# A change to a kernel

A Trainium2 kernel in Tile for eight cores. Each change is traced through the code before it is run; then its result is given, and at the end why.

## The inputs

From the reference program:

~~~python
D_MODEL = 1024
BATCH = 1
SEQ = 512
DEPTH = 1
PLE_DIM = 256
EPS = 1e-6
N_HEADS_MLA = 8
QK_NOPE_DIM = 64
QK_ROPE_DIM = 32
QK_HEAD_DIM = QK_NOPE_DIM + QK_ROPE_DIM
V_HEAD_DIM = 64
Q_LORA_RANK = 768
KV_LORA_RANK = 256
MLA_WIDTH = N_HEADS_MLA * V_HEAD_DIM
ROPE_BASE = 10000.0
Q_BLOCK = 128
HYENA_WIDTH = 512
FILTER_EMB_DIM = 33
FILTER_ORDER = 64
DECAY_TARGET = 1e-2
FAST_DECAY_PCT = 0.3
SLOW_DECAY_PCT = 1.5
MIX_WIDTH = MLA_WIDTH + HYENA_WIDTH
IN_PROJ_WIDTH = Q_LORA_RANK + KV_LORA_RANK + QK_ROPE_DIM + 3 * HYENA_WIDTH
D_FF = 2816
kernel_name = "hybrid_mla_hyena_convffn_ple_block"
_first_inputs = setup_float32
_narrow_inputs = setup_float32
~~~

## The kernel

This version passes the check below. Parts that the changes do not touch are left out, as marked.

~~~python
import math
from contextlib import ExitStack
import numpy as np
import ml_dtypes
import concourse.bass as bass
from concourse import mybir
BF = mybir.dt.bfloat16
F32 = mybir.dt.float32
HF = mybir.dt.float16
AF = mybir.ActivationFunctionType
OP = mybir.AluOpType
AX = mybir.AxisListType
MT = [(0, 128), (128, 128), (256, 96)]
GROUPS = [list(range(8))]
EPS = 1e-6
CORES = ("core_a", "core_b", "hbm")
def input_shard_spec():
    return {
        "p": (None, None, CORES, None),
        "w_uq": (None, None, CORES),
        "w_ukv": (None, None, CORES),
        "w_down": (None, CORES, None),
        "hyena_bias": (None, CORES),
    }
# ... lines 25 to 40 left out
    fb = np.linspace(1e-4, 15, 16, dtype=f32)
# ... lines 42 to 55 left out
def kernel(tc, ins, outs):
    nc = tc.nc
    V, S, G, T, Q = nc.vector, nc.scalar, nc.gpsimd, nc.tensor, nc.sync
    ds = bass.ds
    cf_np, dft_np, dfk_np, z_np, dec_np = _consts()
    cf_d = nc.inline_tensor(cf_np, name="cf_const")
    dft_d = nc.inline_tensor(dft_np, name="dft_const")
    dfk_d = nc.inline_tensor(dfk_np, name="dfk_const")
    z_d = nc.inline_tensor(z_np, name="z_const")
    dec_d = nc.inline_tensor(dec_np, name="dec_const")
    id_d = nc.inline_tensor(np.eye(128).astype(ml_dtypes.bfloat16), name="id_const")
    pid = Q.partition_id()
    with ExitStack() as es:
        sb = es.enter_context(tc.sbuf_pool(name="sb", bufs=1))
        pp = es.enter_context(tc.psum_pool(name="pp", bufs=1))
        ET = mybir.EngineType
        es.enter_context(tc.manual_schedule(engines={ET.PE, ET.Activation, ET.SP, ET.DVE, ET.Pool}))
        nps = [0]
        def ps(shape, dt=F32, tag="mm", bufs=6):
            nps[0] += 1
            return pp.tile(shape, dt, name=f"ps{nps[0]}", tag=tag, bufs=bufs)
        def pss(shape, dt=F32):
            return ps(shape, dt, tag="px", bufs=1)
        def st(shape, dt, name, tag=None, bufs=1):
            return sb.tile(shape, dt, name=name, tag=tag or name, bufs=bufs)
        def after(a, b, sync=True):
            tc.add_manual_dep(a.ins, b.ins.name, mybir.DependencyInfo(
                mybir.DependencyClass.Sync if sync else mybir.DependencyClass.NoSync, mybir.DependencyReason.DATA), reason="order")
# ... lines 84 to 86 left out
        warm_ps = ps([128, 512], tag="warm", bufs=1)
        def warm(n, cols=512):
            for _ in range(n):
                T.matmul(warm_ps[:, 0:cols], wm[:, 0:128], wm[:, 0:cols], start=True, stop=True)
        fst = st([128, 3, 64], BF, "fst")
        fwbd = st([128, 3, 128], F32, "fwbd")
        G.memset(fst[:, 0], 0.0)
        G.memset(fwbd[:], 0.0)
        ident = st([128, 128], BF, "ident")
        S.dma_start(out=ident[:], in_=id_d[:])
        for h in range(2):
            S.dma_start(out=fst[64 * h:64 * h + 33, 0], in_=ins["filt_w1"][0])
        fbr = st([4, 128], BF, "fbr")
        for j, nm in enumerate(["filt_b1", "filt_b2", "filt_b3", "filt_freq"]):
            G.dma_start(out=fbr[j:j + 1].rearrange("a (h b) -> a h b", h=2), in_=ins[nm][:, :].unsqueeze(1).broadcast_to([1, 2, 64]))
        for j in range(1, 3):
            for h in range(2):
# ... lines 104 to 108 left out
        ind = st([128, 2], BF, "ind")
# ... lines 110 to 112 left out
        ones_b = st([128, 128], BF, "ones_b")
# ... lines 114 to 117 left out
        ones_f = st([128, 128], F32, "ones_f")
# ... lines 119 to 123 left out
        W = ins["w_in"][0].rearrange("(t p) d -> p t d", p=128)
        xd = ins["x"][0].rearrange("(t p) d -> p t d", p=128)
        rmix = st([8, 128], BF, "rmix")
        Q.dma_start(out=rmix[:], in_=ins["norm_mix"][0].rearrange("(a b) -> a b", b=128))
        x_sb = st([128, 4, 1024], BF, "x_sb", tag="A8")
        w0 = st([128, 8, 128], BF, "w0")
        Q.dma_start(out=w0[:, :, 0:96], in_=W[:, :, ds(pid * 96, 96)])
        Q.dma_start(out=w0[:, :, 96:128], in_=W[:, :, ds(pid * 32 + 768, 32)])
        zT = st([128, 256], F32, "zT")
        for i in range(4):
            Q.dma_start(out=x_sb[:, i], in_=xd[:, i])
        gcb = st([128, 1], BF, "gcb")
        Q.dma_start(out=gcb[0:96], in_=ins["q_norm"][0][ds(pid * 96, 96)].rearrange("(a b) -> a b", b=1))
        Q.dma_start(out=gcb[96:128], in_=ins["kv_norm"][0][ds(pid * 32, 32)].rearrange("(a b) -> a b", b=1))
        wh = st([128, 8, 192], BF, "wh")
        for j in range(3):
            Q.dma_start(out=wh[:, :, 64 * j:64 * j + 64], in_=W[:, :, ds(pid * 64 + (1056 + 512 * j), 64)])
        Q.dma_start(out=zT[:], in_=z_d[:])
        wkp = st([128, 8, 32], BF, "wkp")
        Q.dma_start(out=wkp[:], in_=W[:, :, 1024:1056])
        grow = st([1, 192], BF, "grow")
        Q.dma_start(out=grow[:, 0:96], in_=ins["qk_norm_q"][:, :])
        Q.dma_start(out=grow[:, 96:192], in_=ins["qk_norm_k"][:, :])
        crow = st([4, 192], BF, "crow")
        Q.dma_start(out=crow[0:3].rearrange("a (j b) -> a j b", j=3),
                    in_=ins["short_conv_w"][0].rearrange("a (j b) -> a j b", j=3)[:, :, ds(pid * 64, 64)])
        Q.dma_start(out=crow[3:4].rearrange("a (j b) -> a j b", j=3),
                    in_=ins["short_conv_b"].rearrange("a (j b) -> a j b", j=3)[:, :, ds(pid * 64, 64)])
        frow = st([4, 2, 352], BF, "frow")
        Q.dma_start(out=frow[0:3], in_=ins["ffn_conv_w"][0].rearrange("a (j b) -> a j b", j=2)[:, :, ds(pid * 352, 352)])
        Q.dma_start(out=frow[3:4], in_=ins["ffn_conv_b"].rearrange("a (j b) -> a j b", j=2)[:, :, ds(pid * 352, 352)])
        cf = st([128, 256], F32, "cf")
        Q.dma_start(out=cf[:], in_=cf_d[:])
        wuq = st([96, 8, 96], BF, "wuq")
        Q.dma_start(out=wuq[:], in_=ins["w_uq"][0].rearrange("(r p) n -> p r n", p=96))
        wukv = st([128, 8, 128], BF, "wukv")
        Q.dma_start(out=wukv[96:128], in_=ins["w_ukv"][0].rearrange("(r p) n -> p r n", p=32))
# ... lines 161 to 174 left out
        U_ = ins["w_up"][0].rearrange("(t p) d -> p t d", p=128)
        def load(out, in_, dep=None):
            d = Q.dma_start(out=out, in_=in_)
            if dep is not None:
                after(d, dep)
        def loads_mid(dep):
            fo = ins["filt_w_out"][0].rearrange("p (j c) -> p j c", j=2)[:, :, ds(pid * 64, 64)]
            for h in range(2):
                load(fwo[64 * h:64 * h + 64, h].rearrange("p (j c) -> p j c", j=2), fo, dep)
            load(hb[:], ins["hyena_bias"][:, :])
            load(dec[:].rearrange("p a b c -> p (a b) c"), dec_d[:].rearrange("p a b c -> p (a b) c")[:, :, ds(pid * 64, 64)])
            for i in range(4):
                load(dfk[:, i], dfk_d[:, i])
            for i in range(4):
                load(dft[:, i], dft_d[:, i])
            load(rows[0:8, 0:64], ins["out_norm_hyena"][0].rearrange("(a b) -> a b", b=64))
            load(rows[0:8, 64:128], ins["out_norm_attn"][0].rearrange("(a b) -> a b", b=64))
            load(rows[8:16, :], ins["norm_ffn"][0].rearrange("(a b) -> a b", b=128))
            load(xblk[:], ins["x"][0][ds(pid * 64, 64), :])
            wo_a = ins["w_out"][0][0:512].rearrange("(r p) n -> p r n", p=64)
            wo_h = ins["w_out"][0][512:1024].rearrange("(r p) n -> p r n", p=64)
            for j in range(4):
                load(wout[64:128, 2 * j:2 * j + 2], wo_a[:, 2 * j:2 * j + 2])
                load(wout[0:64, 2 * j:2 * j + 2], wo_h[:, 2 * j:2 * j + 2])
            for j in range(2):
                load(wup[:, 0, 4 * j:4 * j + 4], U_[:, 4 * j:4 * j + 4, ds(pid * 352, 352)])
        def loads_late1(dep):
            for j in range(2):
                load(wup[:, 1, 4 * j:4 * j + 4], U_[:, 4 * j:4 * j + 4, ds(pid * 352 + 2816, 352)], dep)
            load(pblk[:], ins["p"][0, 0])
            load(prow[:], ins["ple_norm"][:, :])
            load(wple[:], ins["w_ple"][0].rearrange("(t p) n -> p t n", p=128))
        def loads_late2(dep):
            load(wdn[:, 0:2], ins["w_down"][0][0:256].rearrange("(t p) n -> p t n", p=128), dep)
            load(wdn[0:96, 2], ins["w_down"][0][256:352])
        nr = [0]
        def rsqrt(out, x, shape):
            nr[0] += 1
            k = nr[0]
            I32 = mybir.dt.int32
            ti = st(shape, I32, f"rsi{k}")
            yi = st(shape, I32, f"rsy{k}")
            tf = st(shape, F32, f"rst{k}")
            y = yi[:].bitcast(F32)
            ops = [lambda: V.tensor_scalar(ti[:], x.bitcast(I32), 1, None, op0=OP.logical_shift_right),
                   lambda: V.tensor_scalar(yi[:], ti[:], -1.0, float(0x5F3759DF), op0=OP.mult, op1=OP.add)]
            for it in range(2):
                o = out if it == 1 else y
                ops += [lambda: V.scalar_tensor_tensor(tf[:], y, -0.5, y, op0=OP.mult, op1=OP.mult),
                        lambda: V.tensor_tensor(tf[:], tf[:], x, op=OP.mult),
                        lambda o=o: V.scalar_tensor_tensor(o, tf[:], 1.5, y, op0=OP.add, op1=OP.mult)]
            return ops
        def weave(*lists):
            for k in range(max(len(l) for l in lists)):
                for l in lists:
                    if k < len(l):
                        l[k]()
        def conv3(out, dg, src):
            T.matmul(out(0, 512), dg(1), src(0, 512), start=True, stop=False)
            T.matmul(out(1, 512), dg(0), src(0, 511), start=False, stop=False)
            T.matmul(out(0, 511), dg(2), src(1, 512), start=False, stop=True)
        MAGIC = 12582912.0
        INV2PI = 1.0 / (2.0 * math.pi)
        hcur = [zT]
        fsc = st([128, 4], F32, "fsc")
        h3 = st([128, 256], BF, "h3")
        ftt = [st([128, 256], F32, f"ftt{j}", tag="ftt", bufs=2) for j in range(3)]
        ftm = [st([128, 256], F32, f"ftm{j}", tag="ftm", bufs=1) for j in range(3)]
        fh = [st([128, 256], F32, f"fh{j}") for j in range(2)]
        def filt_a(j):
            pf = ps([128, 256])
            T.matmul(pf[:], fwbd[:, j], hcur[0][:], start=True, stop=True)
            S.activation(ftt[j][:], pf[:], AF.Identity, scale=fsc[:, 3:4], bias=fsc[:, j:j + 1])
        def filt_b(j):
            V.tensor_scalar(ftm[j][:], ftt[j][:], MAGIC, MAGIC, op0=OP.add, op1=OP.subtract)
            V.tensor_tensor(ftt[j][:], ftt[j][:], ftm[j][:], op=OP.subtract)
        def filt_c(j):
            o = fh[j] if j < 2 else h3
            S.activation(o[:], ftt[j][:], AF.Sin, scale=2.0 * math.pi * (1 - 2e-7))
            hcur[0] = o
        ssx = st([128, 4], F32, "ssx")
        junk = st([128, 1024], BF, "junk", tag="f2k", bufs=8)
        def sq_x(i):
            S.activation(junk[:], x_sb[:, i], AF.Square, accum_out=ssx[:, i:i + 1])
        gmix = st([128, 8], F32, "gmix")
        gcf = st([128, 1], F32, "gcf")
        w0h = st([128, 8, 128], HF, "w0h")
        xT = st([128, 8, 512], BF, "xT")
        c_sb = st([128, 2, 256], HF, "c_sb")
        csq = st([128, 2, 256], BF, "csq")
        stt = st([128, 4, 2], F32, "stt")
        ident_f = st([128, 128], F32, "ident_f")
        warm(8)
        pr = pss([128, 8], BF)
        T.transpose(pr[:], rmix[:], ident[0:8, 0:8])
        V.tensor_copy(gmix[:], pr[:])
        V.tensor_copy(ident_f[:], ident[:])
        identh = st([128, 128], HF, "identh")
        V.tensor_copy(identh[:], ident[:])
        warm(2)
        pts, pcs = {}, {}
        def x_tr(i):
            pts[i] = ps([128, 8, 128], BF)
            for c in range(8):
                T.transpose(pts[i][:, c], x_sb[:, i, 128 * c:128 * c + 128], ident[:])
            V.tensor_copy(xT[:, 0:4, 128 * i:128 * i + 128], pts[i][:, 0:4])
            S.activation(xT[:, 4:8, 128 * i:128 * i + 128], pts[i][:, 4:8], AF.Copy)
        def x_mm(i):
            h = i // 2
            if i % 2 == 0:
                pcs[h] = ps([128, 2, 128])
            for c in range(8):
                T.matmul(pcs[h][:, i % 2], w0h[:, c], xT[:, c, 128 * i:128 * i + 128], start=(c == 0), stop=(c == 7))
            if i % 2:
                V.tensor_scalar(c_sb[:, h], pcs[h][:].rearrange("p a b -> p (a b)"), gcf[:], None, op0=OP.mult)
                S.activation(csq[:, h], pcs[h][:].rearrange("p a b -> p (a b)"), AF.Square)
        for hf in range(2):
            G.tensor_tensor(w0h[:, 4 * hf:4 * hf + 4], w0[:, 4 * hf:4 * hf + 4],
                            gmix[:, 4 * hf:4 * hf + 4].unsqueeze(2).broadcast_to([128, 4, 128]), op=OP.mult)
        sq_x(0)
        x_tr(0)
        x_tr(1)
        x_tr(2)
        x_mm(0)
        V.tensor_copy(gcf[:], gcb[:])
        x_mm(1)
        x_tr(3)
        x_mm(2)
        x_mm(3)
        warm(1)
        pst = pss([128, 4, 2])
        for i in range(4):
            T.matmul(pst[:, i], csq[:, i // 2, 128 * (i % 2):128 * (i % 2) + 128], ind[:], start=True, stop=True)
        V.tensor_copy(stt[:], pst[:])
        c_all = [st([128, 8, 256], HF, f"c_all{h}") for h in range(2)]
        st_all = st([128, 8, 8], F32, "st_all")
        whh = st([128, 8, 192], HF, "whh")
        wkph = st([128, 8, 32], HF, "wkph")
        sx = st([128, 4], F32, "sx")
        rx = st([128, 4], F32, "rx")
        dgx = st([128, 4, 128], F32, "dgx")
        sxe = st([128, 4], F32, "sxe")
        gqk = st([128, 192], F32, "gqk")
        cpar = st([128, 2, 4], F32, "cpar")
        rC = st([128, 2, 4, 32], F32, "rC")
        rS = st([128, 2, 4, 32], F32, "rS")
        gkk = st([128, 64], F32, "gkk")
        dgh = st([128, 2, 3, 128], BF, "dgh")
        rbc = st([128, 512], F32, "rbc", tag="f2k", bufs=8)
        with tc.collective(replica_groups=GROUPS, shared_outs=[c_all[0][:], c_all[1][:], st_all[:]], sems=3) as cc:
# ... lines 325 to 329 left out
            for h in range(2):
                G.tensor_copy(fwbd[64 * h:64 * h + 64, :, 64 * h:64 * h + 64], fst[64 * h:64 * h + 64])
            pfb = pss([128, 4], BF)
            T.transpose(pfb[:], fbr[:], ident[0:4, 0:4])
            fb = st([128, 4], F32, "fb")
            V.tensor_copy(fb[:], pfb[:])
            for i in range(1, 4):
                sq_x(i)
            for c in range(8):
                V.tensor_scalar(whh[:, c, 0:128], wh[:, c, 0:128], gmix[:, c:c + 1], None, op0=OP.mult)
                if c == 0:
                    V.tensor_scalar(fsc[:, 3:4], fb[:, 3:4], INV2PI, None, op0=OP.mult)
                if c == 3:
                    V.tensor_scalar(fsc[:, 0:3], fb[:, 0:3], fsc[:, 3:4], None, op0=OP.mult)
            V.tensor_tensor(wkph[:], wkp[:], gmix[:].unsqueeze(2).broadcast_to([128, 8, 32]), op=OP.mult)
            G.tensor_tensor(whh[:, :, 128:192], wh[:, :, 128:192], gmix[:].unsqueeze(2).broadcast_to([128, 8, 64]), op=OP.mult)
            filt_a(0)
            ph1 = ps([128, 512])
            for c in range(8):
                T.matmul(ph1[:], whh[:, c, 0:128], xT[:, c], start=(c == 0), stop=(c == 7))
            pg = pss([128, 192])
            T.matmul(pg[:], ones_b[0:1, :], grow[:], start=True, stop=True)
            S.activation(gqk[:], pg[:], AF.Copy)
            pr3 = pss([128, 2, 4], BF)
            T.transpose(pr3[:, 0], crow[:, 0:128], ident[0:4, 0:4])
            T.transpose(pr3[:, 1], crow[:, 64:192], ident[0:4, 0:4])
            V.tensor_copy(cpar[:], pr3[:])
            ph2 = ps([128, 512])
            for c in range(8):
                T.matmul(ph2[64:128], whh[:, c, 128:192], xT[:, c], start=(c == 0), stop=(c == 7))
            pkp = pss([128, 4, 32])
            for i in range(4):
                for c in range(8):
                    T.matmul(pkp[:, i], xT[:, c, 128 * i:128 * i + 128], wkph[:, c], start=(c == 0), stop=(c == 7))
            filt_b(0)
            filt_c(0)
            V.tensor_scalar(sx[:], ssx[:], 1.0 / 1024, EPS, op0=OP.mult, op1=OP.add)
            kp = st([128, 4, 32], F32, "kp")
            S.activation(kp[:], pkp[:], AF.Copy)
            skq = st([128, 4, 32], F32, "skq")
            S.activation(skq[:], pkp[:], AF.Square)
            weave(rsqrt(rx[:], sx[:], [128, 4]), [lambda: V.tensor_scalar(sxe[:], sx[:], EPS, None, op0=OP.mult)])
            for i in range(4):
                V.tensor_scalar(dgx[:, i], ident_f[:], rx[:, i:i + 1], None, op0=OP.mult)
            rope = cf[:].rearrange("p (i f) -> p i f", i=4)
            for a in (1, 0):
                gpe = gqk[:, 96 * a + 64:96 * a + 96]
                bq = lambda g, n: g.unsqueeze(1).broadcast_to([128, 4, n])
                G.tensor_tensor(rC[:, a], rope[:, :, 0:32], bq(gpe, 32), op=OP.mult)
                G.tensor_tensor(rS[:, a, :, 0:16], rope[:, :, 32:48], bq(gpe[:, 16:32], 16), op=OP.mult)
                G.tensor_tensor(rS[:, a, :, 16:32], rope[:, :, 48:64], bq(gpe[:, 0:16], 16), op=OP.mult)
            G.tensor_tensor(gkk[:], gqk[:, 0:64], gqk[:, 96:160], op=OP.mult)
            cc.wait_inc(s0, i0, acquire=[c_all[0][:]])
            cc.wait_inc(s1, i1, acquire=[c_all[1][:]])
            cc.wait_inc(s2, i2, acquire=[st_all[:]])
        def rope_of(E, dst, src, a, nm):
            kra = st([128, 4, 32], F32, f"ra{nm}")
            krb = st([128, 4, 32], F32, f"rb{nm}")
            E.tensor_tensor(kra[:], src, rC[:, a], op=OP.mult)
            E.tensor_tensor(krb[:, :, 0:16], src[:, :, 16:32], rS[:, a, :, 0:16], op=OP.mult)
            E.tensor_tensor(krb[:, :, 16:32], src[:, :, 0:16], rS[:, a, :, 16:32], op=OP.mult)
            E.tensor_tensor(dst, kra[:], krb[:], op=OP.add)
        fpar = st([128, 6, 4], F32, "fpar")
        dgf = st([128, 6, 3, 128], BF, "dgf")
        def dgf_make(m):
            cn = MT[m][1]
            for j in (m, m + 3):
                for k in range(3):
                    G.tensor_scalar(dgf[0:cn, j, k], ident[0:cn], fpar[0:cn, j, k:k + 1], None, op0=OP.mult)
        pkv = ps([128, 4, 128])
        pq = ps([128, 4, 96])
        for i in range(4):
            o = 128 * (i % 2)
            for r in range(8):
                T.matmul(pkv[:, i], c_all[i // 2][96:128, r, o:o + 128], wukv[96:128, r], start=(r == 0), stop=(r == 7))
        filt_a(1)
        for i in range(4):
# ... lines 407 to 409 left out
        pbc = pss([128, 512])
        for i in range(4):
            T.matmul(pbc[:, 128 * i:128 * i + 128], ones_f[:], dgx[:, i], start=True, stop=True)
        warm(3)
        sqk = st([128, 4, 64], F32, "sqk")
        sqq = st([128, 4, 96], F32, "sqq")
        S.activation(sqk[:], pkv[:, :, 0:64], AF.Square)
        S.activation(rbc[:], pbc[:], AF.Copy)
# ... lines 418 to 420 left out
        skp = st([128, 4], F32, "skp")
        rx2 = st([128, 4], F32, "rx2")
        ms = st([128, 4, 2], F32, "ms")
        mkv = st([128, 4], F32, "mkv")
        al = st([128, 4], F32, "al")
        mq = st([128, 4], F32, "mq")
        tm0 = st([128, 4], F32, "tm0")
        rxm = st([128, 4], F32, "rxm")
        s3 = st([128, 2, 4], F32, "s3")
        nk = st([128, 4], F32, "nk")
        akn = st([128, 4], F32, "akn")
        akp = st([128, 4], F32, "akp")
        nq = st([128, 4], F32, "nq")
        rqs = st([128, 4], F32, "rqs")
        qk = st([128, 2, 4, 96], HF, "qk")
        vt = st([128, 4, 64], HF, "vt")
        bc = lambda a, n: a.unsqueeze(2).broadcast_to([128, 4, n])
        V.tensor_reduce(ms[:], st_all[:].rearrange("p r (i k) -> p i k r", k=2), axis=AX.X, op=OP.add)
        V.tensor_reduce(skp[:], skq[:], axis=AX.X, op=OP.add)
        V.scalar_tensor_tensor(mkv[:], ms[:, :, 1], 1.0 / 256, sxe[:], op0=OP.mult, op1=OP.add)
        weave(rsqrt(al[:], mkv[:], [128, 4]), [
            lambda: V.tensor_tensor(rx2[:], rx[:], rx[:], op=OP.mult),
            lambda: V.scalar_tensor_tensor(mq[:], ms[:, :, 0], 1.0 / 768, sxe[:], op0=OP.mult, op1=OP.add),
            lambda: V.tensor_tensor(skp[:], skp[:], rx2[:], op=OP.mult),
            lambda: V.tensor_scalar(mq[:], mq[:], EPS, None, op0=OP.mult),
            lambda: V.tensor_scalar(skp[:], skp[:], 1.0 / 96, EPS, op0=OP.mult, op1=OP.add),
            lambda: filt_b(1),
            lambda: V.tensor_tensor(tm0[:], skp[:], mkv[:], op=OP.mult)])
        filt_c(1)
        V.tensor_reduce(s3[:, 1], sqk[:], axis=AX.X, op=OP.add)
        V.tensor_tensor(rxm[:], rx[:], al[:], op=OP.mult)
        V.scalar_tensor_tensor(nk[:], s3[:, 1], 1.0 / 96, tm0[:], op0=OP.mult, op1=OP.add)
        V.tensor_tensor(rxm[:], rxm[:], mkv[:], op=OP.mult)
        raq = st([128, 4, 32], F32, "raq")
        rbq = st([128, 4, 32], F32, "rbq")
        qpe = pq[:, :, 64:96]
        weave(rsqrt(akn[:], nk[:], [128, 4]), [
            lambda: V.tensor_tensor(qk[:, 0, :, 0:64], pq[:, :, 0:64], gkk[:].unsqueeze(1).broadcast_to([128, 4, 64]), op=OP.mult),
            lambda: V.tensor_tensor(raq[:], qpe, rC[:, 0], op=OP.mult),
            lambda: V.tensor_tensor(rbq[:, :, 0:16], qpe[:, :, 16:32], rS[:, 0, :, 0:16], op=OP.mult),
            lambda: V.tensor_tensor(rbq[:, :, 16:32], qpe[:, :, 0:16], rS[:, 0, :, 16:32], op=OP.mult)])
        filt_a(2)
        for i in range(4):
            S.activation(vt[:, i], pkv[:, i, 64:128], AF.Copy, scale=al[:, i:i + 1])
        V.tensor_tensor(qk[:, 0, :, 64:96], raq[:], rbq[:], op=OP.add)
# ... lines 466 to 468 left out
        u1 = st([128, 512], BF, "u1", tag="b1k", bufs=6)
        u2 = st([128, 512], BF, "u2", tag="b1k", bufs=6)
        qkT = st([96, 2, 512], HF, "qkT")
        filt_b(2)
        filt_c(2)
        S.preload_act_table_set("natural_log_exp_and_others")
        V.tensor_tensor(u1[:], ph1[:], rbc[:], op=OP.mult)
        V.tensor_tensor(u2[64:128], ph2[64:128], rbc[64:128], op=OP.mult)
        pt = [ps([96, 512], HF) for a in range(2)]
        for a in (0, 1):
            for i in range(4):
                T.transpose(pt[a][:, 128 * i:128 * i + 128], qk[:, a, i], identh[:])
        V.tensor_copy(qkT[:, 0], pt[0][:])
        S.activation(qkT[:, 1], pt[1][:], AF.Copy)
        V.tensor_reduce(s3[:, 0], sqq[:], axis=AX.X, op=OP.add)
        V.scalar_tensor_tensor(nq[:], s3[:, 0], 1.0 / 96, mq[:], op0=OP.mult, op1=OP.add)
        S.activation(rqs[:], nq[:], AF.Ln)
        S.activation(rqs[:], rqs[:], AF.Exp, scale=-0.5, bias=sclt[:])
        for j in range(2):
            for k in range(3):
                V.tensor_scalar(dgh[:, j, k], ident[:], cpar[:, j, k:k + 1], None, op0=OP.mult)
# ... lines 490 to 494 left out
        PT = st([128, 4, 512], HF, "PT")
        ymix = st([128, 512], BF, "ymix")
        pS = []
        def s_mm(i):
            p_ = ps([128, 512])
            T.matmul(p_[:], qkT[:, 0, 128 * i:128 * i + 128], qkT[:, 1], start=True, stop=True)
            pS.append(p_)
        def s_max(i):
            V.reduce_max(mx[:, i:i + 1], pS[i][:], axis=AX.X)
        def s_exp(i):
            V.tensor_scalar(nm[:, i:i + 1], mx[:, i:i + 1], rqs[:, i:i + 1], -1.0, op0=OP.mult, op1=OP.mult)
            S.activation(pe_[:, i], pS[i][:], AF.Exp, scale=rqs[:, i:i + 1], bias=nm[:, i:i + 1], accum_out=sm[:, i:i + 1])
        def p_norm(i):
            V.reciprocal(rs[:, i:i + 1], sm[:, i:i + 1])
            V.tensor_scalar(pe_[:, i], pe_[:, i], rs[:, i:i + 1], None, op0=OP.mult)
        def p_tr(i):
            pt = ps([128, 4, 128], HF)
            for j in range(4):
                T.transpose(pt[:, j], pe_[:, i, 128 * j:128 * j + 128], identh[:])
            return pt
        def p_ev(i, pt):
            if i % 2 == 0:
                V.tensor_copy(PT[:, :, 128 * i:128 * i + 128], pt[:])
            else:
                S.activation(PT[:, :, 128 * i:128 * i + 128], pt[:], AF.Copy)
        def p_pv(i):
            for j in range(4):
                T.matmul(pat[64:128, 128 * i:128 * i + 128], vt[:, j], PT[:, j, 128 * i:128 * i + 128], start=(j == 0), stop=(j == 3))
        for i in range(4):
            s_mm(i)
        pv1 = ps([128, 512])
        conv3(lambda a, b: pv1[:, a:b], lambda k: dgh[:, 0, k], lambda a, b: u1[:, a:b])
        pv2 = ps([128, 512])
        conv3(lambda a, b: pv2[64:128, a:b], lambda k: dgh[64:128, 1, k, 64:128], lambda a, b: u2[64:128, a:b])
# ... lines 529 to 531 left out
        vh = st([128, 512], F32, "vh", tag="f2k", bufs=8)
        S.activation(vh[64:128], pv2[64:128], AF.Identity, bias=cpar[64:128, 1, 3:4])
        pr4 = pss([128, 6, 4], BF)
        for gu in range(2):
            for m, (c0, cn) in enumerate(MT):
                T.transpose(pr4[0:cn, gu * 3 + m], frow[:, gu, c0:c0 + cn], ident[0:4, 0:4])
# ... lines 538 to 544 left out
        uu = st([128, 512], BF, "uu", tag="b1k", bufs=6)
        V.scalar_tensor_tensor(uu[64:128], pv1[64:128], cpar[64:128, 0, 3:4], vh[64:128], op0=OP.add, op1=OP.mult)
# ... lines 547 to 558 left out
        for m, (c0, cn) in enumerate(MT):
            V.tensor_copy(fpar[0:cn, m:6:3], pr4[0:cn, m:6:3])
        dgf_make(0)
# ... lines 562 to 604 left out
        py = ps([64, 512])
# ... lines 606 to 640 left out
        for hf in range(2):
            V.tensor_tensor(yn[:, 4 * hf:4 * hf + 4], yg[:, 4 * hf:4 * hf + 4], rn[:].unsqueeze(1).broadcast_to([128, 4, 64]), op=OP.mult)
        for hf in range(2):
# ... lines 644 to 647 left out
        for hf in range(2):
# ... lines 649 to 750 left out
        incs, pds = [], {}
        def down(c, ms):
            if 0 in ms:
                pds[c] = ps([128, 512])
            for m in ms:
                cn = MT[m][1]
                T.matmul(pds[c][:], wdn[0:cn, m, 128 * c:128 * c + 128], act[0:cn, m], start=(m == 0), stop=(m == 2))
        with tc.collective(replica_groups=GROUPS, shared_outs=[d[:] for d in dn], sems=4) as cc:
            def down_out(c):
                dst = part[:, c // 2, :, c % 2]
                pd = pds[c]
                if c % 2 == 0:
                    V.tensor_copy(dst, pd[:].rearrange("p (s t) -> p s t", s=8))
                else:
                    S.activation(dst, pd[:].rearrange("p (s t) -> p s t", s=8), AF.Copy)
                    k = c // 2
                    incs.append(cc.remote_dma_broadcast_einops(
                        dn[k][:].rearrange("p r a t -> p r (a t)"), part[:, k].rearrange("p s a t -> p s (a t)"),
                        remote_sem=cc.sems[k], rearrange="R p S f -> S p R f"))
# ... lines 770 to 785 left out
        def dn_sum(k):
            for r in range(8):
                T.matmul(px[:, 2 * k:2 * k + 2], ident[:], dn[k][:, r], start=False, stop=(r == 7), skip_group_check=True)
            V.tensor_copy(x2[:, 2 * k:2 * k + 2], px[:, 2 * k:2 * k + 2])
        def gate(k):
            for c in (2 * k, 2 * k + 1):
                for hf in range(2):
                    T.matmul(pgt[64 * hf:64 * hf + 64], x2[:, c], wgt[:, c, 512 * hf:512 * hf + 512], start=(c == 0), stop=(c == 7))
                hf = c // 4
                T.matmul(pxt[64 * hf:64 * hf + 64, 128 * (c % 4):128 * (c % 4) + 128], x2[:, c], ident[:], start=True, stop=True)
# ... lines 796 to 817 left out
        for hf in range(2):
            Q.dma_start(out=od[hf], in_=fin[64 * hf:64 * hf + 64])
~~~

## The check

Each version is built for the chip and then run in the instruction-level simulator with its race detector on. The run must end, and the outputs must be finite and agree with the reference within bounds. A version can fail by a data race, a semaphore race, a deadlock, NaN or inf, wrong values, a read of memory that it has not written, or a refusal by the build. The simulator fills memory that was never written with NaN and refuses most reads of bytes that still belong to an earlier tile. Tile gives a tile its slot at its first write; tiles of one tag take their slots in the order in which the code first writes them, while other ready work may be reordered; a deadlock over slots is found when the kernel is built.

## Change 1, to the kernel above

~~~diff
--- before.py
+++ after.py
@@ -94,11 +94,16 @@
         G.memset(fwbd[:], 0.0)
         ident = st([128, 128], BF, "ident")
         S.dma_start(out=ident[:], in_=id_d[:])
-        for h in range(2):
-            S.dma_start(out=fst[64 * h:64 * h + 33, 0], in_=ins["filt_w1"][0])
         fbr = st([4, 128], BF, "fbr")
         for j, nm in enumerate(["filt_b1", "filt_b2", "filt_b3", "filt_freq"]):
             G.dma_start(out=fbr[j:j + 1].rearrange("a (h b) -> a h b", h=2), in_=ins[nm][:, :].unsqueeze(1).broadcast_to([1, 2, 64]))
+        grow = st([1, 192], BF, "grow")
+        G.dma_start(out=grow[:, 0:96], in_=ins["qk_norm_q"][:, :])
+        G.dma_start(out=grow[:, 96:192], in_=ins["qk_norm_k"][:, :])
+        zT = st([128, 256], F32, "zT")
+        for h in range(2):
+            S.dma_start(out=fst[64 * h:64 * h + 33, 0], in_=ins["filt_w1"][0])
+        S.dma_start(out=zT[:], in_=z_d[:])
         for j in range(1, 3):
             for h in range(2):
                 S.dma_start(out=fst[64 * h:64 * h + 64, j], in_=ins[f"filt_w{j + 1}"][0])
@@ -129,31 +134,26 @@
         w0 = st([128, 8, 128], BF, "w0")
         Q.dma_start(out=w0[:, :, 0:96], in_=W[:, :, ds(pid * 96, 96)])
         Q.dma_start(out=w0[:, :, 96:128], in_=W[:, :, ds(pid * 32 + 768, 32)])
-        zT = st([128, 256], F32, "zT")
         for i in range(4):
             Q.dma_start(out=x_sb[:, i], in_=xd[:, i])
         gcb = st([128, 1], BF, "gcb")
         Q.dma_start(out=gcb[0:96], in_=ins["q_norm"][0][ds(pid * 96, 96)].rearrange("(a b) -> a b", b=1))
         Q.dma_start(out=gcb[96:128], in_=ins["kv_norm"][0][ds(pid * 32, 32)].rearrange("(a b) -> a b", b=1))
-        wh = st([128, 8, 192], BF, "wh")
-        for j in range(3):
-            Q.dma_start(out=wh[:, :, 64 * j:64 * j + 64], in_=W[:, :, ds(pid * 64 + (1056 + 512 * j), 64)])
-        Q.dma_start(out=zT[:], in_=z_d[:])
-        wkp = st([128, 8, 32], BF, "wkp")
-        Q.dma_start(out=wkp[:], in_=W[:, :, 1024:1056])
-        grow = st([1, 192], BF, "grow")
-        Q.dma_start(out=grow[:, 0:96], in_=ins["qk_norm_q"][:, :])
-        Q.dma_start(out=grow[:, 96:192], in_=ins["qk_norm_k"][:, :])
         crow = st([4, 192], BF, "crow")
         Q.dma_start(out=crow[0:3].rearrange("a (j b) -> a j b", j=3),
                     in_=ins["short_conv_w"][0].rearrange("a (j b) -> a j b", j=3)[:, :, ds(pid * 64, 64)])
         Q.dma_start(out=crow[3:4].rearrange("a (j b) -> a j b", j=3),
                     in_=ins["short_conv_b"].rearrange("a (j b) -> a j b", j=3)[:, :, ds(pid * 64, 64)])
+        wh = st([128, 8, 192], BF, "wh")
+        for j in range(3):
+            Q.dma_start(out=wh[:, :, 64 * j:64 * j + 64], in_=W[:, :, ds(pid * 64 + (1056 + 512 * j), 64)])
+        wkp = st([128, 8, 32], BF, "wkp")
+        Q.dma_start(out=wkp[:], in_=W[:, :, 1024:1056])
+        cf = st([128, 256], F32, "cf")
+        Q.dma_start(out=cf[:], in_=cf_d[:])
         frow = st([4, 2, 352], BF, "frow")
         Q.dma_start(out=frow[0:3], in_=ins["ffn_conv_w"][0].rearrange("a (j b) -> a j b", j=2)[:, :, ds(pid * 352, 352)])
         Q.dma_start(out=frow[3:4], in_=ins["ffn_conv_b"].rearrange("a (j b) -> a j b", j=2)[:, :, ds(pid * 352, 352)])
-        cf = st([128, 256], F32, "cf")
-        Q.dma_start(out=cf[:], in_=cf_d[:])
         wuq = st([96, 8, 96], BF, "wuq")
         Q.dma_start(out=wuq[:], in_=ins["w_uq"][0].rearrange("(r p) n -> p r n", p=96))
         wukv = st([128, 8, 128], BF, "wukv")
@@ -245,9 +245,9 @@
             pf = ps([128, 256])
             T.matmul(pf[:], fwbd[:, j], hcur[0][:], start=True, stop=True)
             S.activation(ftt[j][:], pf[:], AF.Identity, scale=fsc[:, 3:4], bias=fsc[:, j:j + 1])
-        def filt_b(j):
-            V.tensor_scalar(ftm[j][:], ftt[j][:], MAGIC, MAGIC, op0=OP.add, op1=OP.subtract)
-            V.tensor_tensor(ftt[j][:], ftt[j][:], ftm[j][:], op=OP.subtract)
+        def filt_b(j, E=V):
+            E.tensor_scalar(ftm[j][:], ftt[j][:], MAGIC, MAGIC, op0=OP.add, op1=OP.subtract)
+            E.tensor_tensor(ftt[j][:], ftt[j][:], ftm[j][:], op=OP.subtract)
         def filt_c(j):
             o = fh[j] if j < 2 else h3
             S.activation(o[:], ftt[j][:], AF.Sin, scale=2.0 * math.pi * (1 - 2e-7))
@@ -256,7 +256,7 @@
         junk = st([128, 1024], BF, "junk", tag="f2k", bufs=8)
         def sq_x(i):
             S.activation(junk[:], x_sb[:, i], AF.Square, accum_out=ssx[:, i:i + 1])
-        gmix = st([128, 8], F32, "gmix")
+        gmix = st([128, 8], BF, "gmix")
         gcf = st([128, 1], F32, "gcf")
         w0h = st([128, 8, 128], HF, "w0h")
         xT = st([128, 8, 512], BF, "xT")
@@ -264,21 +264,41 @@
         csq = st([128, 2, 256], BF, "csq")
         stt = st([128, 4, 2], F32, "stt")
         ident_f = st([128, 128], F32, "ident_f")
+        identh = st([128, 128], HF, "identh")
+        gqk = st([128, 192], F32, "gqk")
+        fb = st([128, 4], F32, "fb")
+        cpar = st([128, 2, 4], F32, "cpar")
+        fpar = st([128, 6, 4], F32, "fpar")
+        sx = st([128, 4], F32, "sx")
+        rx = st([128, 4], F32, "rx")
+        sxe = st([128, 4], F32, "sxe")
+        dgx = st([128, 4, 128], F32, "dgx")
+        whh = st([128, 8, 192], HF, "whh")
+        wkph = st([128, 8, 32], HF, "wkph")
         warm(8)
         pr = pss([128, 8], BF)
         T.transpose(pr[:], rmix[:], ident[0:8, 0:8])
         V.tensor_copy(gmix[:], pr[:])
         V.tensor_copy(ident_f[:], ident[:])
-        identh = st([128, 128], HF, "identh")
         V.tensor_copy(identh[:], ident[:])
+        V.tensor_tensor(w0h[:], w0[:], gmix[:].unsqueeze(2).broadcast_to([128, 8, 128]), op=OP.mult)
         warm(2)
+        sm1 = pss([128, 512])
+        T.matmul(sm1[:, 0:192], ones_b[0:1, :], grow[:], start=True, stop=True)
+        T.matmul(sm1[:, 192:196], fbr[:], ident[0:4, 0:4], start=True, stop=True)
+        V.tensor_copy(fb[:], sm1[:, 192:196])
+        V.tensor_copy(gqk[:], sm1[:, 0:192])
+        V.tensor_scalar(fsc[:, 3:4], fb[:, 3:4], INV2PI, None, op0=OP.mult)
+        for h in range(2):
+            G.tensor_copy(fwbd[64 * h:64 * h + 64, :, 64 * h:64 * h + 64], fst[64 * h:64 * h + 64])
+        V.tensor_scalar(fsc[:, 0:3], fb[:, 0:3], fsc[:, 3:4], None, op0=OP.mult)
         pts, pcs = {}, {}
         def x_tr(i):
             pts[i] = ps([128, 8, 128], BF)
             for c in range(8):
                 T.transpose(pts[i][:, c], x_sb[:, i, 128 * c:128 * c + 128], ident[:])
-            V.tensor_copy(xT[:, 0:4, 128 * i:128 * i + 128], pts[i][:, 0:4])
-            S.activation(xT[:, 4:8, 128 * i:128 * i + 128], pts[i][:, 4:8], AF.Copy)
+            for hf in range(2):
+                V.tensor_copy(xT[:, 4 * hf:4 * hf + 4, 128 * i:128 * i + 128], pts[i][:, 4 * hf:4 * hf + 4])
         def x_mm(i):
             h = i // 2
             if i % 2 == 0:
@@ -288,34 +308,34 @@
             if i % 2:
                 V.tensor_scalar(c_sb[:, h], pcs[h][:].rearrange("p a b -> p (a b)"), gcf[:], None, op0=OP.mult)
                 S.activation(csq[:, h], pcs[h][:].rearrange("p a b -> p (a b)"), AF.Square)
-        for hf in range(2):
-            G.tensor_tensor(w0h[:, 4 * hf:4 * hf + 4], w0[:, 4 * hf:4 * hf + 4],
-                            gmix[:, 4 * hf:4 * hf + 4].unsqueeze(2).broadcast_to([128, 4, 128]), op=OP.mult)
+        warm(1)
+        x_tr(0)
         sq_x(0)
-        x_tr(0)
+        warm(1, 256)
         x_tr(1)
+        sq_x(1)
+        filt_a(0)
+        filt_b(0, G)
+        x_mm(0)
         x_tr(2)
-        x_mm(0)
         V.tensor_copy(gcf[:], gcb[:])
         x_mm(1)
+        filt_c(0)
+        sq_x(2)
         x_tr(3)
         x_mm(2)
+        sq_x(3)
         x_mm(3)
-        warm(1)
-        pst = pss([128, 4, 2])
+        filt_a(1)
+        sm2 = pss([128, 512])
         for i in range(4):
-            T.matmul(pst[:, i], csq[:, i // 2, 128 * (i % 2):128 * (i % 2) + 128], ind[:], start=True, stop=True)
-        V.tensor_copy(stt[:], pst[:])
+            T.matmul(sm2[:, 2 * i:2 * i + 2], csq[:, i // 2, 128 * (i % 2):128 * (i % 2) + 128], ind[:], start=True, stop=True)
+        for j in range(2):
+            T.matmul(sm2[:, 8 + 4 * j:12 + 4 * j], crow[:, 64 * j:64 * j + 128], ident[0:4, 0:4], start=True, stop=True)
+        V.tensor_copy(stt[:].rearrange("p a b -> p (a b)"), sm2[:, 0:8])
+        V.tensor_copy(cpar[:].rearrange("p a b -> p (a b)"), sm2[:, 8:16])
         c_all = [st([128, 8, 256], HF, f"c_all{h}") for h in range(2)]
         st_all = st([128, 8, 8], F32, "st_all")
-        whh = st([128, 8, 192], HF, "whh")
-        wkph = st([128, 8, 32], HF, "wkph")
-        sx = st([128, 4], F32, "sx")
-        rx = st([128, 4], F32, "rx")
-        dgx = st([128, 4, 128], F32, "dgx")
-        sxe = st([128, 4], F32, "sxe")
-        gqk = st([128, 192], F32, "gqk")
-        cpar = st([128, 2, 4], F32, "cpar")
         rC = st([128, 2, 4, 32], F32, "rC")
         rS = st([128, 2, 4, 32], F32, "rS")
         gkk = st([128, 64], F32, "gkk")
@@ -327,58 +347,62 @@
             i1 = cc.remote_dma_broadcast_einops(c_all[1][:], c_sb[:, 1], remote_sem=s1, repeat="R p f -> S p R f")
             i2 = cc.remote_dma_broadcast_einops(st_all[:], stt[:].rearrange("p a b -> p (a b)"), remote_sem=s2, repeat="R p f -> S p R f")
             loads_mid(cc.last_trigger)
-            for h in range(2):
-                G.tensor_copy(fwbd[64 * h:64 * h + 64, :, 64 * h:64 * h + 64], fst[64 * h:64 * h + 64])
-            pfb = pss([128, 4], BF)
-            T.transpose(pfb[:], fbr[:], ident[0:4, 0:4])
-            fb = st([128, 4], F32, "fb")
-            V.tensor_copy(fb[:], pfb[:])
-            for i in range(1, 4):
-                sq_x(i)
-            for c in range(8):
-                V.tensor_scalar(whh[:, c, 0:128], wh[:, c, 0:128], gmix[:, c:c + 1], None, op0=OP.mult)
-                if c == 0:
-                    V.tensor_scalar(fsc[:, 3:4], fb[:, 3:4], INV2PI, None, op0=OP.mult)
-                if c == 3:
-                    V.tensor_scalar(fsc[:, 0:3], fb[:, 0:3], fsc[:, 3:4], None, op0=OP.mult)
-            V.tensor_tensor(wkph[:], wkp[:], gmix[:].unsqueeze(2).broadcast_to([128, 8, 32]), op=OP.mult)
+            V.tensor_tensor(whh[:, :, 0:128], wh[:, :, 0:128], gmix[:].unsqueeze(2).broadcast_to([128, 8, 128]), op=OP.mult)
             G.tensor_tensor(whh[:, :, 128:192], wh[:, :, 128:192], gmix[:].unsqueeze(2).broadcast_to([128, 8, 64]), op=OP.mult)
-            filt_a(0)
+            V.tensor_scalar(sx[:], ssx[:], 1.0 / 1024, EPS, op0=OP.mult, op1=OP.add)
+            weave(rsqrt(rx[:], sx[:], [128, 4]), [
+                lambda: V.tensor_scalar(sxe[:], sx[:], EPS, None, op0=OP.mult),
+                lambda: filt_b(1),
+                lambda: V.tensor_tensor(wkph[:], wkp[:], gmix[:].unsqueeze(2).broadcast_to([128, 8, 32]), op=OP.mult)])
+            filt_c(1)
+            for i in range(4):
+                V.tensor_scalar(dgx[:, i], ident_f[:], rx[:, i:i + 1], None, op0=OP.mult)
+            warm(1)
             ph1 = ps([128, 512])
             for c in range(8):
                 T.matmul(ph1[:], whh[:, c, 0:128], xT[:, c], start=(c == 0), stop=(c == 7))
-            pg = pss([128, 192])
-            T.matmul(pg[:], ones_b[0:1, :], grow[:], start=True, stop=True)
-            S.activation(gqk[:], pg[:], AF.Copy)
-            pr3 = pss([128, 2, 4], BF)
-            T.transpose(pr3[:, 0], crow[:, 0:128], ident[0:4, 0:4])
-            T.transpose(pr3[:, 1], crow[:, 64:192], ident[0:4, 0:4])
-            V.tensor_copy(cpar[:], pr3[:])
-            ph2 = ps([128, 512])
-            for c in range(8):
-                T.matmul(ph2[64:128], whh[:, c, 128:192], xT[:, c], start=(c == 0), stop=(c == 7))
             pkp = pss([128, 4, 32])
             for i in range(4):
                 for c in range(8):
                     T.matmul(pkp[:, i], xT[:, c, 128 * i:128 * i + 128], wkph[:, c], start=(c == 0), stop=(c == 7))
-            filt_b(0)
-            filt_c(0)
-            V.tensor_scalar(sx[:], ssx[:], 1.0 / 1024, EPS, op0=OP.mult, op1=OP.add)
+            filt_a(2)
             kp = st([128, 4, 32], F32, "kp")
             S.activation(kp[:], pkp[:], AF.Copy)
             skq = st([128, 4, 32], F32, "skq")
             S.activation(skq[:], pkp[:], AF.Square)
-            weave(rsqrt(rx[:], sx[:], [128, 4]), [lambda: V.tensor_scalar(sxe[:], sx[:], EPS, None, op0=OP.mult)])
+            filt_b(2)
+            filt_c(2)
+            pbc = ps([128, 512])
             for i in range(4):
-                V.tensor_scalar(dgx[:, i], ident_f[:], rx[:, i:i + 1], None, op0=OP.mult)
+                T.matmul(pbc[:, 128 * i:128 * i + 128], ones_f[:], dgx[:, i], start=True, stop=True)
+            S.activation(rbc[:], pbc[:], AF.Copy)
+            S.preload_act_table_set("natural_log_exp_and_others")
+            ph2 = ps([128, 512])
+            for c in range(8):
+                T.matmul(ph2[64:128], whh[:, c, 128:192], xT[:, c], start=(c == 0), stop=(c == 7))
+            sm3 = pss([128, 6, 4])
+            for gu in range(2):
+                for m, (c0, cn) in enumerate(MT):
+                    T.matmul(sm3[0:cn, gu * 3 + m], frow[:, gu, c0:c0 + cn], ident[0:4, 0:4], start=True, stop=True)
+            u1 = st([128, 512], BF, "u1", tag="b1k", bufs=6)
+            u2 = st([128, 512], BF, "u2", tag="b1k", bufs=6)
+            V.tensor_tensor(u1[:], ph1[:], rbc[:], op=OP.mult)
+            V.tensor_tensor(u2[64:128], ph2[64:128], rbc[64:128], op=OP.mult)
+            for m, (c0, cn) in enumerate(MT):
+                V.tensor_copy(fpar[0:cn, m:6:3], sm3[0:cn, m:6:3])
             rope = cf[:].rearrange("p (i f) -> p i f", i=4)
-            for a in (1, 0):
+            def rope_tab(a):
                 gpe = gqk[:, 96 * a + 64:96 * a + 96]
                 bq = lambda g, n: g.unsqueeze(1).broadcast_to([128, 4, n])
                 G.tensor_tensor(rC[:, a], rope[:, :, 0:32], bq(gpe, 32), op=OP.mult)
                 G.tensor_tensor(rS[:, a, :, 0:16], rope[:, :, 32:48], bq(gpe[:, 16:32], 16), op=OP.mult)
                 G.tensor_tensor(rS[:, a, :, 16:32], rope[:, :, 48:64], bq(gpe[:, 0:16], 16), op=OP.mult)
+            rope_tab(1)
+            rope_tab(0)
             G.tensor_tensor(gkk[:], gqk[:, 0:64], gqk[:, 96:160], op=OP.mult)
+            for j in range(2):
+                for k in range(3):
+                    G.tensor_scalar(dgh[:, j, k], ident[:], cpar[:, j, k:k + 1], None, op0=OP.mult)
             cc.wait_inc(s0, i0, acquire=[c_all[0][:]])
             cc.wait_inc(s1, i1, acquire=[c_all[1][:]])
             cc.wait_inc(s2, i2, acquire=[st_all[:]])
@@ -389,7 +413,6 @@
             E.tensor_tensor(krb[:, :, 0:16], src[:, :, 16:32], rS[:, a, :, 0:16], op=OP.mult)
             E.tensor_tensor(krb[:, :, 16:32], src[:, :, 0:16], rS[:, a, :, 16:32], op=OP.mult)
             E.tensor_tensor(dst, kra[:], krb[:], op=OP.add)
-        fpar = st([128, 6, 4], F32, "fpar")
         dgf = st([128, 6, 3, 128], BF, "dgf")
         def dgf_make(m):
             cn = MT[m][1]
@@ -402,19 +425,18 @@
             o = 128 * (i % 2)
             for r in range(8):
                 T.matmul(pkv[:, i], c_all[i // 2][96:128, r, o:o + 128], wukv[96:128, r], start=(r == 0), stop=(r == 7))
-        filt_a(1)
         for i in range(4):
             o = 128 * (i % 2)
             for r in range(8):
                 T.matmul(pq[:, i], c_all[i // 2][0:96, r, o:o + 128], wuq[:, r], start=(r == 0), stop=(r == 7))
-        pbc = pss([128, 512])
-        for i in range(4):
-            T.matmul(pbc[:, 128 * i:128 * i + 128], ones_f[:], dgx[:, i], start=True, stop=True)
+        pv1 = ps([128, 512])
+        conv3(lambda a, b: pv1[:, a:b], lambda k: dgh[:, 0, k], lambda a, b: u1[:, a:b])
+        pv2 = ps([128, 512])
+        conv3(lambda a, b: pv2[64:128, a:b], lambda k: dgh[64:128, 1, k, 64:128], lambda a, b: u2[64:128, a:b])
         warm(3)
         sqk = st([128, 4, 64], F32, "sqk")
         sqq = st([128, 4, 96], F32, "sqq")
         S.activation(sqk[:], pkv[:, :, 0:64], AF.Square)
-        S.activation(rbc[:], pbc[:], AF.Copy)
         S.activation(sqq[:], pq[:], AF.Square)
         krp = st([128, 4, 32], F32, "krp")
         rope_of(G, krp[:], kp[:], 1, "k")
@@ -438,55 +460,52 @@
         V.tensor_reduce(ms[:], st_all[:].rearrange("p r (i k) -> p i k r", k=2), axis=AX.X, op=OP.add)
         V.tensor_reduce(skp[:], skq[:], axis=AX.X, op=OP.add)
         V.scalar_tensor_tensor(mkv[:], ms[:, :, 1], 1.0 / 256, sxe[:], op0=OP.mult, op1=OP.add)
-        weave(rsqrt(al[:], mkv[:], [128, 4]), [
-            lambda: V.tensor_tensor(rx2[:], rx[:], rx[:], op=OP.mult),
-            lambda: V.scalar_tensor_tensor(mq[:], ms[:, :, 0], 1.0 / 768, sxe[:], op0=OP.mult, op1=OP.add),
-            lambda: V.tensor_tensor(skp[:], skp[:], rx2[:], op=OP.mult),
-            lambda: V.tensor_scalar(mq[:], mq[:], EPS, None, op0=OP.mult),
-            lambda: V.tensor_scalar(skp[:], skp[:], 1.0 / 96, EPS, op0=OP.mult, op1=OP.add),
-            lambda: filt_b(1),
-            lambda: V.tensor_tensor(tm0[:], skp[:], mkv[:], op=OP.mult)])
-        filt_c(1)
+        V.tensor_tensor(rx2[:], rx[:], rx[:], op=OP.mult)
+        V.scalar_tensor_tensor(mq[:], ms[:, :, 0], 1.0 / 768, sxe[:], op0=OP.mult, op1=OP.add)
+        V.tensor_tensor(skp[:], skp[:], rx2[:], op=OP.mult)
+        V.tensor_scalar(mq[:], mq[:], EPS, None, op0=OP.mult)
+        V.tensor_scalar(skp[:], skp[:], 1.0 / 96, EPS, op0=OP.mult, op1=OP.add)
+        V.tensor_tensor(tm0[:], skp[:], mkv[:], op=OP.mult)
+        lkv = st([128, 4], F32, "lkv")
+        ial = st([128, 4], F32, "ial")
+        S.activation(lkv[:], mkv[:], AF.Ln)
+        S.activation(al[:], lkv[:], AF.Exp, scale=-0.5)
+        S.activation(ial[:], lkv[:], AF.Exp, scale=0.5)
+        S.activation(sqk[:], pkv[:, :, 0:64], AF.Square)
+        V.tensor_tensor(rxm[:], rx[:], ial[:], op=OP.mult)
         V.tensor_reduce(s3[:, 1], sqk[:], axis=AX.X, op=OP.add)
-        V.tensor_tensor(rxm[:], rx[:], al[:], op=OP.mult)
         V.scalar_tensor_tensor(nk[:], s3[:, 1], 1.0 / 96, tm0[:], op0=OP.mult, op1=OP.add)
-        V.tensor_tensor(rxm[:], rxm[:], mkv[:], op=OP.mult)
+        S.activation(sqq[:], pq[:], AF.Square)
+        S.activation(akn[:], nk[:], AF.Ln)
+        S.activation(akn[:], akn[:], AF.Exp, scale=-0.5)
         raq = st([128, 4, 32], F32, "raq")
         rbq = st([128, 4, 32], F32, "rbq")
         qpe = pq[:, :, 64:96]
-        weave(rsqrt(akn[:], nk[:], [128, 4]), [
-            lambda: V.tensor_tensor(qk[:, 0, :, 0:64], pq[:, :, 0:64], gkk[:].unsqueeze(1).broadcast_to([128, 4, 64]), op=OP.mult),
-            lambda: V.tensor_tensor(raq[:], qpe, rC[:, 0], op=OP.mult),
-            lambda: V.tensor_tensor(rbq[:, :, 0:16], qpe[:, :, 16:32], rS[:, 0, :, 0:16], op=OP.mult),
-            lambda: V.tensor_tensor(rbq[:, :, 16:32], qpe[:, :, 0:16], rS[:, 0, :, 16:32], op=OP.mult)])
-        filt_a(2)
-        for i in range(4):
-            S.activation(vt[:, i], pkv[:, i, 64:128], AF.Copy, scale=al[:, i:i + 1])
-        V.tensor_tensor(qk[:, 0, :, 64:96], raq[:], rbq[:], op=OP.add)
+        V.tensor_tensor(qk[:, 0, :, 0:64], pq[:, :, 0:64], gkk[:].unsqueeze(1).broadcast_to([128, 4, 64]), op=OP.mult)
+        V.tensor_tensor(raq[:], qpe, rC[:, 0], op=OP.mult)
         V.tensor_tensor(akp[:], akn[:], rxm[:], op=OP.mult)
         V.tensor_tensor(qk[:, 1, :, 0:64], pkv[:, :, 0:64], bc(akn[:], 64), op=OP.mult)
         V.tensor_tensor(qk[:, 1, :, 64:96], krp[:], bc(akp[:], 32), op=OP.mult)
-        u1 = st([128, 512], BF, "u1", tag="b1k", bufs=6)
-        u2 = st([128, 512], BF, "u2", tag="b1k", bufs=6)
+        V.tensor_tensor(rbq[:, :, 0:16], qpe[:, :, 16:32], rS[:, 0, :, 0:16], op=OP.mult)
+        V.tensor_tensor(rbq[:, :, 16:32], qpe[:, :, 0:16], rS[:, 0, :, 16:32], op=OP.mult)
+        V.tensor_tensor(qk[:, 0, :, 64:96], raq[:], rbq[:], op=OP.add)
+        V.tensor_reduce(s3[:, 0], sqq[:], axis=AX.X, op=OP.add)
+        for i in range(4):
+            S.activation(vt[:, i], pkv[:, i, 64:128], AF.Copy, scale=al[:, i:i + 1])
+        vh = st([128, 512], F32, "vh", tag="f2k", bufs=8)
+        S.activation(vh[64:128], pv2[64:128], AF.Identity, bias=cpar[64:128, 1, 3:4])
         qkT = st([96, 2, 512], HF, "qkT")
-        filt_b(2)
-        filt_c(2)
-        S.preload_act_table_set("natural_log_exp_and_others")
-        V.tensor_tensor(u1[:], ph1[:], rbc[:], op=OP.mult)
-        V.tensor_tensor(u2[64:128], ph2[64:128], rbc[64:128], op=OP.mult)
-        pt = [ps([96, 512], HF) for a in range(2)]
-        for a in (0, 1):
+        pt = {}
+        for a in (1, 0):
+            pt[a] = ps([96, 512], HF)
             for i in range(4):
                 T.transpose(pt[a][:, 128 * i:128 * i + 128], qk[:, a, i], identh[:])
+        S.activation(qkT[:, 1], pt[1][:], AF.Copy)
+        V.scalar_tensor_tensor(nq[:], s3[:, 0], 1.0 / 96, mq[:], op0=OP.mult, op1=OP.add)
         V.tensor_copy(qkT[:, 0], pt[0][:])
-        S.activation(qkT[:, 1], pt[1][:], AF.Copy)
-        V.tensor_reduce(s3[:, 0], sqq[:], axis=AX.X, op=OP.add)
-        V.scalar_tensor_tensor(nq[:], s3[:, 0], 1.0 / 96, mq[:], op0=OP.mult, op1=OP.add)
         S.activation(rqs[:], nq[:], AF.Ln)
         S.activation(rqs[:], rqs[:], AF.Exp, scale=-0.5, bias=sclt[:])
-        for j in range(2):
-            for k in range(3):
-                V.tensor_scalar(dgh[:, j, k], ident[:], cpar[:, j, k:k + 1], None, op0=OP.mult)
+        dgf_make(0)
         mx = st([128, 4], F32, "mx")
         nm = st([128, 4], F32, "nm")
         sm = st([128, 4], F32, "sm")
@@ -522,19 +541,11 @@
                 T.matmul(pat[64:128, 128 * i:128 * i + 128], vt[:, j], PT[:, j, 128 * i:128 * i + 128], start=(j == 0), stop=(j == 3))
         for i in range(4):
             s_mm(i)
-        pv1 = ps([128, 512])
-        conv3(lambda a, b: pv1[:, a:b], lambda k: dgh[:, 0, k], lambda a, b: u1[:, a:b])
-        pv2 = ps([128, 512])
-        conv3(lambda a, b: pv2[64:128, a:b], lambda k: dgh[64:128, 1, k, 64:128], lambda a, b: u2[64:128, a:b])
+        uu = st([128, 512], BF, "uu", tag="b1k", bufs=6)
         s_max(0)
         s_max(1)
         s_exp(0)
-        vh = st([128, 512], F32, "vh", tag="f2k", bufs=8)
-        S.activation(vh[64:128], pv2[64:128], AF.Identity, bias=cpar[64:128, 1, 3:4])
-        pr4 = pss([128, 6, 4], BF)
-        for gu in range(2):
-            for m, (c0, cn) in enumerate(MT):
-                T.transpose(pr4[0:cn, gu * 3 + m], frow[:, gu, c0:c0 + cn], ident[0:4, 0:4])
+        V.scalar_tensor_tensor(uu[64:128], pv1[64:128], cpar[64:128, 0, 3:4], vh[64:128], op0=OP.add, op1=OP.mult)
         phf = ps([128, 4, 2, 64])
         for i in range(4):
             T.matmul(phf[:, i].rearrange("p a b -> p (a b)"), h3[:, 128 * (i % 2):128 * (i % 2) + 128], fwo[:, i // 2], start=True, stop=(i > 0))
@@ -542,8 +553,6 @@
                 T.matmul(phf[:, i, 0], e0[:], hb[:], start=False, stop=True)
         s_exp(1)
         s_max(2)
-        uu = st([128, 512], BF, "uu", tag="b1k", bufs=6)
-        V.scalar_tensor_tensor(uu[64:128], pv1[64:128], cpar[64:128, 0, 3:4], vh[64:128], op0=OP.add, op1=OP.mult)
         put = ps([128, 4, 64], BF)
         for i in range(4):
             T.transpose(put[:, i], uu[64:128, 128 * i:128 * i + 128], ident[64:128, 64:128])
@@ -556,9 +565,6 @@
         G.tensor_tensor(hsd[:, 0], hd[:, :, 0], hd[:, :, 1], op=OP.add)
         G.tensor_tensor(hsd[:, 1], hd[:, :, 0], hd[:, :, 1], op=OP.subtract)
         s_max(3)
-        for m, (c0, cn) in enumerate(MT):
-            V.tensor_copy(fpar[0:cn, m:6:3], pr4[0:cn, m:6:3])
-        dgf_make(0)
         uT = st([128, 4, 64], BF, "uT")
         V.tensor_copy(uT[:], put[:])
         s_exp(3)
~~~

### Trace

1. Hunks in the diff's order:
- `grow` goes from the Q queue to G, `zT` from Q to S, and the `filt_w1` loads follow `fbr` in the text.
- The Q loads are reordered: `crow`, `wh`, `wkp`, `cf`, `frow`.
- `filt_b` gains an engine argument, and `gmix` becomes BF.
- Several `st` declarations move up; `w0h` is made by V.
- New px tiles `sm1`, `sm2`, `sm3` replace `pst`, `pfb`, `pg`, `pr3`, `pr4`.
- All of `xT` is evacuated by V; `filt_a/b/c` and `sq_x` move earlier.
- `pbc` goes from tag px to mm; `u1`, `u2`, `fpar`, the `dgh` build and `conv3` move up, with `dgh` on G.
- Two `rsqrt` calls become Ln/Exp pairs with new tiles `lkv` and `ial`; `sqk` and `sqq` are written twice.
- `pt` becomes a dict, built in the order 1, 0. `vh` and `uu` move up, `fpar` copies and `dgf_make(0)` too.

2. First inputs. `G.memset(fst[:, 0], 0.0)` stays ahead of the `filt_w1` DMA, so rows 33 to 63 and 97 to 127 of plane 0 remain zero and rows 0 to 32 and 64 to 96 get weights. Planes 1 and 2 get 64 rows for each h from the retained S loop. Does the earlier `G.tensor_copy(fwbd...)` read unwritten bytes? All three planes have text-earlier writers on all 128 partitions, and Tile orders them. `fwbd` off the diagonal is zero from its memset. Closed.

3. `gmix` as BF. `pr` is BF, so the copy loses nothing. Its old use as a pointer scalar, `gmix[:, c:c + 1]`, is deleted; the three printed replacements are `tensor_tensor` products with broadcasts [128,8,128], [128,8,64] and [128,8,32]. `w0h` on V reads SBUF `w0` and `gmix`, both legal. Values are unchanged. Closed.

4. `sm1`, one 2 KiB bank. `ones_b[0:1]` ([1,128]) against `grow` ([1,192]) fills columns 0:192; `fbr` ([4,128]) against `ident[0:4, 0:4]` fills 192:196 with fbr transposed. Does the second `start=True` damage the first result? The Trainium skill's PSUM page says that flag clears bits and not data, and nothing accumulates on 0:192 afterwards. V reads exactly 0:196. The fill of `ones_b` is in the omitted lines 114 to 117 or nearby, still before this use.

`fsc[:, 3:4]` is written from `fb` before `fsc[:, 0:3]`, and both before `filt_a(0)`. Good.

5. `sm2`. i = 0 writes 0:2, i = 3 writes 6:8. j = 0 takes crow 0:128 into 8:12; j = 1 takes crow 64:192 into 12:16. The flattening of `stt` [128,4,2] is 0:8 and that of `cpar` [128,2,4] is 8:16, matching the old `pr3` slices. `sm3` for m = 0 writes 128 rows at indices 0 and 3, and for m = 2 writes 96 rows at 2 and 5; V reads `[0:cn, m:6:3]` only. No unwritten byte is read.

6. Filter chain. `hcur[0]` changes at trace time: `filt_a(0)` uses zT, `filt_c(0)` sets fh[0] before `filt_a(1)`, and the weave then `filt_c(1)` come before `filt_a(2)`. The weave runs `sxe`, `filt_b(1)`, `wkph` at k = 0, 1, 2 beside eight rsqrt operations. Slots: `ftt` has 2; ftt[2] needs ftt[0], whose last reader `filt_c(0)` precedes it on S. `ftm` has 1; ftm[1] needs ftm[0], read last by `filt_b(0, G)`, earlier. Is `filt_b` on G legal? `ftt` and `ftm` are SBUF F32, and the skill gives GpSimd's ordinary elementwise path as fp32, so the MAGIC rounding holds. Closed.

7. Does px (one slot) deadlock? Order: pr, sm1, sm2, pkp, sm3. `gmix` copy frees pr; the `gqk` copy frees sm1; the `cpar` copy frees sm2; `skq` frees pkp before sm3's first matmul in the text. sm3 is freed by `fpar`, before any later px user. Every release precedes the next write in program order. Closed.

8. Does mm (six slots) deadlock? First writes:
- 1 pts0, 2 pts1, 3 pf0, 4 pcs0, 5 pts2, 6 pts3, 7 pcs1, 8 pf1, 9 ph1, 10 pf2, 11 pbc, 12 ph2.
- 13 pkv, 14 pq, 15 pv1, 16 pv2, 17 pt1, 18 pt0, 19 to 22 pS0 to pS3, 23 phf, 24 put.

At 13, ph1 and ph2 are already consumed by `u1` and `u2`, and pbc by `rbc`. 13 to 18 fill all six.

At 19, pkv's last reader is `vt`, pq's is `rbq`, pv2's is `vh`, and the pt tiles' are the `qkT` copies, all earlier. Only pv1 lives; four pS plus pv1 make five.

Under strict rotation pS2 would take pv1's slot and wait on pv1's readers, `uu` among them. On V, `uu` stands behind `s_max(0)`, `s_max(1)` and the `nm` of `s_exp(0)`, which need only pS0 and pS1, already issued on PE. Tile allocates from the free slots, so no cycle here. phf and put follow `uu` with three pS live.

9. Ln/Exp algebra. Formerly `rxm = rx * al * mkv` with al = mkv^-0.5, which is rx·mkv^0.5. Now `ial = exp(0.5·ln mkv)` and `rxm = rx·ial`: equal. `akn` is nk^-0.5. mkv and nk are sums of squares plus positive EPS terms, so Ln is finite. `preload_act_table_set` follows `filt_c(2)`, the last printed Sin.

10. Does the second `sqk` write race with a reader? The `s3[:, 1]` reduce follows the second write; `sqq`'s reduce does too. The first writes are wasted but harmless, both on S, and Tile tracks the write after write.

11. `dgh` on G: inputs `ident` and `cpar` and output are SBUF, complete before `conv3` by text. `rope_tab` reads `gqk`, written from sm1, and `cf`. `dgx` precedes `pbc`. `uu` reads one PSUM operand, pv1, with `vh` in SBUF. `u1` reads ph1 and SBUF `rbc`. No two-PSUM operand and no PSUM on G.

12. Engine order: `rx` needs all four `sq_x`, now before the collective; `x_sb` readers all stay ahead. f2k first writes remain junk, rbc, vh, and b1k u1, u2, uu. `qk[:, 0, :, 64:96]` and both `qk[:, 1]` parts are written before the transposes; `pt[1]` then `pt[0]` land in `qkT` 1 and 0. `rmix` and `fbr` loads precede their transposes or matmuls. No semaphore is added; `s0` to `s2` waits remain in the block. Lines 325 to 329 are only partly visible, but the visible triggers still follow `c_sb` and `stt`. Space shrinks: six 16-byte rsqrt tiles go and two small tiles come.

13. Weighing: no fault was followed to a failure. The riskiest new access is pS2's first write while pv1 still waits for `uu`; it closes because pS2 takes another free slot; `uu` depends only on pS0, pS1 and `vh`, all issued earlier. The remaining risk is in omitted lines, such as an unseen use of `gmix` or `pat`'s tag. The forecast is a pass.

Verdict before the run: it passes the check (chance of passing: 86 in 100).

### Result

The version passed the check.

## Why change 1 passed

A near version read memory that it had not written, or went out of bounds:

~~~text
concourse.bass_interp.WorkerFailure: Worker process crashed during simulation: 2 (exit code 1), 3 (exit code 1), 4 (exit code 1), 5 (exit code 1), 6 (exit code 1), 7 (exit code 1), 8 (exit code 1)
Worker 2 raised RuntimeError: Attempt to read data for sbuf tensor u2_497 (id: 89) accessed memory that's uninitialized
(The other workers' errors are in this exception's `raised`, and on stderr.)
~~~

From that version to this one:

~~~diff
--- before.py
+++ after.py
@@ -388,4 +388,5 @@
             u2 = st([128, 512], BF, "u2", tag="b1k", bufs=6)
             V.tensor_tensor(u1[:], ph1[:], rbc[:], op=OP.mult)
+            V.tensor_tensor(u2[64:128], ph2[64:128], rbc[64:128], op=OP.mult)
             for m, (c0, cn) in enumerate(MT):
                 V.tensor_copy(fpar[0:cn, m:6:3], sm3[0:cn, m:6:3])
@@ -457,5 +458,4 @@
         vt = st([128, 4, 64], HF, "vt")
         bc = lambda a, n: a.unsqueeze(2).broadcast_to([128, 4, n])
-        V.tensor_tensor(u2[64:128], ph2[64:128], rbc[64:128], op=OP.mult)
         V.tensor_reduce(ms[:], st_all[:].rearrange("p r (i k) -> p i k r", k=2), axis=AX.X, op=OP.add)
         V.tensor_reduce(skp[:], skq[:], axis=AX.X, op=OP.add)
~~~

The place that the near version breaks is the conv input `u2`. The change moves `conv3(lambda a, b: pv2[64:128, a:b], ...)`, which reads `u2[64:128, a:b]`, up ahead of `warm(3)`, so the product that fills `u2` must stand earlier still. Here `V.tensor_tensor(u2[64:128], ph2[64:128], rbc[64:128], op=OP.mult)` follows the `u1` product, after `rbc` and the `ph2` matmuls and before both `conv3` calls. Only partitions 64 to 127 are written, and `conv3` reads only those.

In the near version that line stood after `bc = lambda a, n: ...`, below the `conv3` that reads it. Tile takes dependencies from the order in which the code issues accesses, so a read coded ahead of its only writer gets no wait on it. The message reports exactly this kind of read: "sbuf tensor u2_497" accessed memory that is "uninitialized". It names the tensor but not the reading instruction; the `pv2` matmuls are the likely reader. The two versions differ only in where this line stands. The refusal comes from the message; the order comes from the code.

The PSUM slots also hold: `pv1` keeps its slot past `uu`, and the `pS` tiles take others; of the `pS` tiles the operations ahead of `uu` on V need only `pS[0]` and `pS[1]`.

On a chip. No chip run of this version is shown, and a pass in the simulator leaves that open.

The trace in hindsight. No step states the `u2` order outright: step 8 only implies it, saying that at tile 13 ph1 and ph2 are "already consumed by `u1` and `u2`" while pv2 is tile 16, and step 11 checks `dgh` before `conv3`, not `u2`. The pass closes that gap.

Step 3, "the three printed replacements": there are four products with `gmix`, two of them [128,8,128]; only the `whh[:, :, 0:128]` one replaces the pointer scalar.

Step 8, "phf and put follow `uu` with three pS live": true at `phf`; at `put`, `s_exp(1)` has been coded, leaving two.

Step 13, "`uu` depends only on pS0, pS1 and `vh`": its operands are `pv1`, `cpar` and `vh`; pS0 and pS1 enter by V's queue.

Steps 4, 7 and 12 rest partly on left-out lines (the `ones_b` fill, the later px users, the collective's opening); the passing run settles these for the simulator.

To carry over. When a consumer such as `conv3` is moved earlier in a Tile kernel, check that the line writing each of its operands, on the partitions it reads, is still coded above it.
